# A change to a kernel

A Trainium2 kernel in raw Bass. Each change is traced through the code before it is run; then its result is given, and at the end why.

## The inputs

From the reference program:

~~~python
D_MODEL = 1024
BATCH = 1
SEQ = 1024
DEPTH = 2
GRID_W = 64
CTX_LEN = 256
HEAD_DIM = 64
ROPE_THETA = 10000.0
ROPE_PAIRS_PER_AXIS = HEAD_DIM // 4
QBLOCK = 128
WINDOW = 128
A_HEADS = 8
A_KV_HEADS = 2
B_HEADS = 4
B_V_DIM = 2 * HEAD_DIM
C_HEADS = 8
C_KV_HEADS = 2
N_BRANCHES = 3
A_WIDTH = A_HEADS * HEAD_DIM
B_WIDTH = B_HEADS * B_V_DIM
C_WIDTH = C_HEADS * HEAD_DIM
Q_SIZES = (A_HEADS * HEAD_DIM, B_HEADS * 2 * HEAD_DIM, C_HEADS * HEAD_DIM, N_BRANCHES * D_MODEL)
KV_SIZES = (A_KV_HEADS * HEAD_DIM, A_KV_HEADS * HEAD_DIM, B_HEADS * 2 * HEAD_DIM, B_HEADS * B_V_DIM,
            C_KV_HEADS * HEAD_DIM, C_KV_HEADS * HEAD_DIM)
Q_COLS = sum(Q_SIZES)
IN_COLS = Q_COLS + sum(KV_SIZES)
N_GROUPS = 4
EXPERTS_PER_GROUP = 8
N_EXPERTS = N_GROUPS * EXPERTS_PER_GROUP
TOP_K = 2
EXPERT_HIDDEN = D_MODEL // 2
N_MOD = 6
EPS = 1e-6
NEG_INF = -1e30
kernel_name = "hybrid_diffusion_backbone_ctx_prefix"
~~~

The reference program's inputs, by name, type and shape:

~~~text
x: float32 [1, 1024, 1024]
c: float32 [1, 1024]
ctx: float32 [1, 256, 1024]
c_ctx: float32 [1024]
w_ada: float32 [2, 1024, 6144]
b_ada: float32 [2, 6144]
w_in: float32 [2, 1024, 6144]
a_qnorm: float32 [2, 64]
a_knorm: float32 [2, 64]
b_qnorm: float32 [2, 64]
b_knorm: float32 [2, 64]
c_qnorm: float32 [2, 64]
c_knorm: float32 [2, 64]
lambda_q1: float32 [2, 64]
lambda_k1: float32 [2, 64]
lambda_q2: float32 [2, 64]
lambda_k2: float32 [2, 64]
b_subln: float32 [2, 128]
c_sink: float32 [2, 8]
w_branch_a: float32 [2, 512, 1024]
w_branch_b: float32 [2, 512, 1024]
w_branch_c: float32 [2, 512, 1024]
w_out: float32 [2, 1024, 1024]
w_router_group: float32 [2, 1024, 4]
w_router_expert: float32 [2, 1024, 32]
w_exp_gate: float32 [2, 32, 1024, 512]
w_exp_up: float32 [2, 32, 1024, 512]
w_exp_down: float32 [2, 32, 512, 1024]
~~~

## The kernel

This version passes the check below. Parts that the changes do not touch are left out, as marked.

~~~python
from collections import namedtuple
from contextlib import ExitStack
import math
import numpy as np
import concourse.bass as bass
from concourse import mybir
P = 128
F32 = mybir.dt.float32
F32R = mybir.dt.float32r
BF16 = mybir.dt.bfloat16
I32 = mybir.dt.int32
U32 = mybir.dt.uint32
# ... lines 13 to 16 left out
DEPTH, D, SEQ, CTX = 2, 1024, 1024, 256
T = SEQ + CTX
NT, NL = T // P, SEQ // P
KD = D // P
HD = 64
N_MOD = 6
# ... lines 23 to 27 left out
HALF = 256
# ... lines 29 to 31 left out
NG, EG, NE, EH = 4, 8, 32, 512
MAX_JOBS = (2 * T // P + NE) // 2 * 2
Y_COLS = 3 * 512
class Event:
    def __init__(self, sem, slots=0, unit=1):
        self.sem, self.slots, self.unit = sem, slots, unit
    def done(self, g):
        return (g + (1 + self.slots)) * self.unit
# ... lines 40 to 43 left out
def later(g, lag):
    return not isinstance(g, int) or g >= lag
def take_waits(eng, taken):
    eng.sem_inc(taken.sem, 1)
class Stage:
# ... lines 49 to 54 left out
    def sb(self, name, shape, dt=F32, ctx=None):
        return (ctx or self.ctx).enter_context(self.nc.sbuf_tensor(f"{self.name}_{name}", shape, dt))
    def ps(self, name, shape, ctx=None):
        return (ctx or self.ctx).enter_context(self.nc.psum_tensor(f"{self.name}_{name}", shape, F32))
# ... lines 59 to 64 left out
    def dma(self, name, slots=0):
        return Event(self.sem(name), slots, 16)
    def pool_dma(self, name):
        return Event(Stage.whole_kernel.enter_context(self.nc.semaphore(f"{self.name}_{name}")), 0, 16)
# ... lines 69 to 78 left out
                def _(sp):
                    for a, b in runs:
                        sp.sem_clear(range(a, b))
        return self.ctx.__exit__(*a)
def stage_modulation(nc, io, scr):
    GROUPS, STRIPS, RING = N_MOD * D // 2048, 4, 12
    with Stage(nc, "modulation") as st:
# ... lines 86 to 90 left out
        acc = [st.ps(f"mod_acc{b}", [P, 512]) for b in range(2)]
# ... lines 92 to 94 left out
        stored = [st.dma(f"mod_stored{b}") for b in range(2)]
        used = st.event("piece_used")
        add = st.event("mod_bias_added")
# ... lines 98 to 100 left out
        with nc.Block() as block:
            @block.sync
            def _(sp):
                sp.dma_start(cT[:, :, :], io["c_cols"]).then_inc(c_in.sem, 16)
                for g in range(GROUPS):
                    c0 = g * 2048
                    for k in range(KD):
                        i = g * KD + k
                        if later(i, RING):
                            sp.wait_ge(used.sem, used.done(i - RING))
                        sp.dma_start(w[i % RING][:, :], io["w_ada"][0, k * P:(k + 1) * P, c0:c0 + 2048]
                                     ).then_inc(w_in[i % RING].sem, 16)
            @block.scalar
            def _(act):
                act.wait_ge(c_in.sem, c_in.done(0))
                act.activation(sT[:, :, :], cT[:, :, :], ACT.Silu).then_inc(silu.sem, 1)
                for g in range(GROUPS):
                    for j in range(STRIPS):
                        act.dma_start(bias[32 * j:32 * j + 2, g, :],
                                      io["b_ada"][0, columns(g, j)].partition_broadcast(2)
                                      ).then_inc(b_in.sem, 16)
                for g in range(GROUPS):
                    act.wait_ge(add.sem, add.done(g * STRIPS + STRIPS - 1))
                    for j in range(STRIPS):
                        act.dma_start(scr["mod"][0, :, columns(g, j)],
                                      row[g % 2][32 * j:32 * j + 2, :]).then_inc(stored[g % 2].sem, 16)
                for b in range(2):
                    act.wait_ge(stored[b].sem, stored[b].done((GROUPS + 1 - b) // 2 * STRIPS - 1))
            @block.tensor
            def _(pe):
                pe.wait_ge(silu.sem, silu.done(0))
                for g in range(GROUPS):
                    if later(g, 2):
                        pe.wait_ge(add.sem, add.done((g - 2) * STRIPS + STRIPS - 1))
                    for k in range(KD):
                        i = g * KD + k
                        pe.wait_ge(w_in[i % RING].sem, w_in[i % RING].done(i // RING))
                        for j in range(STRIPS):
                            m = pe.matmul(acc[g % 2][32 * j:32 * j + 2, :], sT[:, k, :],
                                          w[i % RING][:, j * 512:(j + 1) * 512], start=(k == 0), stop=(k == KD - 1))
                        m.then_inc(used.sem, 1)
            @block.vector
            def _(dve):
                dve.wait_ge(b_in.sem, b_in.done(GROUPS * STRIPS - 1))
                for g in range(GROUPS):
                    dve.wait_ge(used.sem, used.done(g * KD + KD - 1))
                    if later(g, 2):
                        dve.wait_ge(stored[g % 2].sem, stored[g % 2].done((g // 2) * STRIPS - 1))
                    for j in range(STRIPS):
                        q = slice(32 * j, 32 * j + 2)
                        dve.tensor_tensor(row[g % 2][q, :], acc[g % 2][q, :], bias[q, g, :], ALU.add
                                          ).then_inc(add.sem, 1)
def mod_rows(scr, l, j, dst, eng):
    return eng.dma_start(dst, scr["mod"][l, :, j * D:(j + 1) * D].partition_broadcast(P))
# ... lines 155 to 160 left out
def stage_project(nc, io, scr, l, nq):
    with Stage(nc, f"project{l}") as st:
        ident = st.sb("ident", [P, P])
        hT = st.sb("hT", [P, 2, KD, T], F32R)
        with ExitStack() as inner:
            project_heads(nc, io, scr, l, nq, st, inner, ident, hT)
def project_heads(nc, io, scr, l, nq, st, inner, ident, hT):
    def sb(name, shape, dt=F32):
        return st.sb(name, shape, dt, inner)
# ... lines 170 to 174 left out
    square = [sb(f"square{b}", [P, HALF]) for b in range(2)]
    normed = [sb(f"normed{b}", [P, HALF]) for b in range(2)]
    by_cos = [sb(f"by_cos{b}", [P, HALF]) for b in range(2)]
    by_sin = [sb(f"by_sin{b}", [P, HALF]) for b in range(2)]
    turned = [sb(f"turned{b}", [P, HALF]) for b in range(2)]
    halves = [sb(f"halves{b}", [P, 4, 2, HD], F32R) for b in range(2)]
    staged = [sb(f"staged{b}", [P, 4, P], F32R) for b in range(2)]
    v_staged = [sb(f"v_staged{b}", [P, HALF]) for b in range(2)]
    stat = sb("head_stat", [P, 2, 4, 4])
    RING = 3
    rows = sb("mod_rows", [P, 2, D])
# ... lines 186 to 198 stand in the diff
    tab, w_hi, w_lo = st.event("rope_tables"), st.event("w_hi"), st.event("w_lo")
    mm, sq, ss, ms, rt, rs = (st.event("projected"), st.event("head_squares"), st.event("head_sums"),
                              st.event("head_mean_squares"), st.event("head_roots"), st.event("head_rstd"))
# ... lines 202 to 204 left out
    tr, ev, v_ev = st.event("head_transposed"), st.event("head_staged"), st.event("values_staged")
    qk_out = [st.dma(f"heads_stored{b}") for b in range(2)]
    v_out = [st.dma(f"values_stored{b}") for b in range(2)]
    NQ2, NT2 = 2 * nq, 2 * NT
    n_norm = 3 * NQ2 + NT2 + NT
# ... lines 210 to 216 left out
    def is_value(p, s):
        return isinstance(p, int) and (p == 5 or (p == 4 and s >= NT))
# ... lines 219 to 244 left out
    with nc.Block() as block:
        @block.sync
        def _(sp):
            def load_rows(who):
                for j in range(2):
                    sp.dma_start(rows[:, j, :], scr["mod"][l, who, j * D:(j + 1) * D].partition_broadcast(P)
                                 ).then_inc(rows_in.sem, 16)
            def load_x(t):
                if later(t, RING):
                    sp.wait_ge(ntr.sem, ntr.done(t - RING))
                sp.dma_start(xh[t % RING][:, :], stream_rows(io, scr, l, t)).then_inc(x_in[t % RING].sem, 16)
            def load(p, hf):
                if later(p * 2 + hf, 2):
                    sp.wait_ge(w_lo.sem, w_lo.done(p * 2 + hf - 2))
                sp.dma_start(w_raw[hf][:, :, :], w_in[:, :, ds((p * 2 + hf) * HALF, HALF)]
                             ).then_inc(raw_in[hf].sem, 16)
# ... lines 261 to 263 left out
            def store(p, s):
                g, b, t = first(p) + s, s % 2, tile_of(p, s)
                if is_value(p, s):
                    sp.wait_ge(v_ev.sem, v_ev.done(g - n_norm))
# ... lines 268 to 281 left out
            sp.dma_start(ident[:, :], io["k_ident"]).then_inc(const_in.sem, 16)
# ... lines 283 to 289 left out
            def body(p):
                for s in range(steps(p)):
                    if isinstance(p, int) and p == 0:
                        if s + RING < NT:
                            load_x(s + RING)
                        if s == NL - 2:
                            sp.wait_ge(nhd.sem, nhd.done(NL - 1))
                            load_rows(1)
                        if s in range(NQ2 - 2 * KD // 2, NQ2):
                            n = s - (NQ2 - 2 * KD // 2)
                            if n == 0:
                                sp.wait_ge(nlo.sem, nlo.done(NT - 1))
# ... lines 302 to 311 left out
            for b in range(2):
                sp.wait_ge(qk_out[b].sem, qk_out[b].done(n_norm // 2 - 1))
                sp.wait_ge(v_out[b].sem, v_out[b].done((3 * NT) // 2 - 1))
        @block.scalar
        def _(act):
            def split(p, hf):
                act.wait_ge(raw_in[hf].sem, raw_in[hf].done(p))
                if not isinstance(p, int) or p > 0:
                    act.wait_ge(mm.sem, mm.done(first(p - 1) + (hf + 1) * steps(p - 1) // 2 - 1))
                act.copy(w_split[hf][:, 0, :, :], w_raw[hf][:, :, :]).then_inc(w_hi.sem, 1)
            def stage_heads(p, s):
# ... lines 323 to 326 left out
                act.copy(staged[b][:, :, :], turn[b][:, :].rearrange("p (h n) -> p h n", h=4)).then_inc(ev.sem, 1)
            def round_heads(p, s):
# ... lines 329 to 332 left out
                act.copy(halves[b][:, :, 0, :], turned[b][:, :].rearrange("p (h d) -> p h d", h=4)
                         ).then_inc(hh.sem, 1)
            def norm(t):
                b = t % 2
                act.wait_ge(x_in[t % RING].sem, x_in[t % RING].done(t // RING))
                act.activation(x_square[:, :], xh[t % RING][:, :], ACT.Square,
                               accum_out=n_stat[:, b, 0:1]).then_inc(nsq.sem, 1)
                act.wait_ge(nms.sem, nms.done(t))
# ... lines 341 to 347 stand in the diff
                    g, b = first(p) + s, s % 2
                    if isinstance(p, int) and p == 0:
                        if s + 2 < NT:
                            norm(s + 2)
                        if s + 1 < NT:
# ... lines 353 to 358 left out
                    lag = exists(q) and not is_value(q, r)
                    if is_value(p, s):
                        q1, r1 = lagged(p, s - 1)
                        if not is_value(q1, r1):
                            round_heads(q1, r1)
                        if lag:
                            stage_heads(q, r)
                        act.wait_ge(mm.sem, mm.done(g))
                        if later(uses(p, s) - n_norm // 2, 1):
                            act.wait_ge(v_out[b].sem, v_out[b].done(uses(p, s) - n_norm // 2 - 1))
                        act.copy(v_staged[b][:, :], acc[s % 4][:, 0:HALF]).then_inc(v_ev.sem, 1)
                        continue
                    act.wait_ge(mm.sem, mm.done(g))
                    if later(g, 2):
                        act.wait_ge(ss.sem, ss.done(g - 2))
                    act.activation(square[b][:, :], acc[s % 4][:, 0:HALF], ACT.Square).then_inc(sq.sem, 1)
                    act.wait_ge(ms.sem, ms.done(g))
                    act.activation(stat[:, b, 2, :], stat[:, b, 1, :], ACT.Sqrt).then_inc(rt.sem, 1)
                    q1, r1 = lagged(p, s - 1)
                    if exists(q1):
                        round_heads(q1, r1)
# ... lines 380 to 387 left out
        def _(dve):
# ... lines 389 to 399 left out
            def norm(t):
                b, x = t % 2, xh[t % RING]
                if t == 0 or t == NL:
                    dve.wait_ge(rows_in.sem, rows_in.done(2 * (t // NL) + 1))
                    dve.tensor_scalar(rows[:, 1, :], rows[:, 1, :], 1.0, None, ALU.add).then_inc(plus1.sem, 1)
                    dve.wait_ge(plus1.sem, plus1.done(t // NL))
                dve.wait_ge(nsq.sem, nsq.done(t))
                dve.tensor_scalar(n_stat[:, b, 1:2], n_stat[:, b, 0:1], 1.0 / D, EPS, ALU.mult, ALU.add
# ... lines 408 to 413 left out
                dve.wait_ge(nsc.sem, nsc.done(t))
                dve.tensor_tensor(x[:, :], x[:, :], rows[:, 0, :], ALU.add).then_inc(nhd.sem, 1)
# ... lines 416 to 422 stand in the diff
                    g, b = first(p) + s, s % 2
                    if isinstance(p, int) and p == 0:
                        if s + 2 < NT:
                            norm(s + 2)
                        if s + 1 < NT:
# ... lines 428 to 437 left out
                    dve.wait_ge(sq.sem, sq.done(g))
                    dve.tensor_reduce(stat[:, b, 0, :], square[b][:, :].rearrange("p (h d) -> p h d", h=4),
                                      AX.X, ALU.add).then_inc(ss.sem, 1)
                    dve.wait_ge(ss.sem, ss.done(g))
                    dve.tensor_scalar(stat[:, b, 1, :], stat[:, b, 0, :], 1.0 / HD, EPS, ALU.mult, ALU.add
# ... lines 443 to 446 left out
                    dve.reciprocal(stat[:, b, 3, :], stat[:, b, 2, :]).then_inc(rs.sem, 1)
                    dve.wait_ge(rs.sem, rs.done(g))
                    if later(g, 2):
                        dve.wait_ge(sn.sem, sn.done(g - 2))
                    dve.tensor_tensor(normed[b][:, :].rearrange("p (h d) -> p h d", h=4),
                                      acc[s % 4][:, 0:HALF].rearrange("p (h d) -> p h d", h=4),
                                      stat[:, b, 3, :].unsqueeze(2).to_broadcast([P, 4, HD]), ALU.mult
                                      ).then_inc(y.sem, 1)
                    dve.wait_ge(y.sem, y.done(g))
                    if isinstance(g, int) and g == 0:
                        dve.wait_ge(tab.sem, tab.done(3 - 1))
# ... lines 458 to 465 left out
            split(0, 0)
            norm_lo(0)
# ... lines 468 to 475 stand in the diff
            def rest_of_heads(p, s):
                g, b = first(p) + s, s % 2
# ... lines 478 to 480 left out
            def body(p):
                for s in range(steps(p)):
                    q, r = lagged(p, s - 1)
                    if is_value(p, s):
                        if not is_value(q, r):
# ... lines 486 to 496 left out
                                                   table_of(kind, p, s, 1, h1 - h0)[:, :, half_ * 32:half_ * 32 + 32],
                                                   ALU.mult)
# ... lines 499 to 508 stand in the diff
            make_table(0)
            pool.wait_ge(tab.sem, tab.done(3 - 1))
            pairs(pool, body)
        @block.tensor
        def _(pe):
            def transposes(p, s):
                g, b = first(p) + s, s % 2
                pe.wait_ge(hl.sem, hl.done(g))
                pe.wait_ge(hh.sem, hh.done(g))
                if later(g, 2):
                    pe.wait_ge(ev.sem, ev.done(g - 2))
                for h in range(4):
                    m = pe.transpose(turn[b][:, h * P:(h + 1) * P],
                                     halves[b][:, h, :, :].rearrange("p c d -> p (c d)").bitcast(F32), ident[:, :])
# ... lines 523 to 532 stand in the diff
                    g, t, hf = first(p) + s, tile_of(p, s), s // (steps(p) // 2)
                    if isinstance(p, int) and p == 0:
                        if s + 1 < NT:
                            norm_transposes(s + 1)
                        elif s < NT:
                            pe.wait_ge(nlo.sem, nlo.done(s))
                    if t == 0:
                        pe.wait_ge(w_lo.sem, w_lo.done(p * 2 + hf))
                    if is_value(p, s) and g - n_norm >= 4:
                        pe.wait_ge(v_ev.sem, v_ev.done(g - n_norm - 4))
                    else:
                        if later(g, 4):
                            pe.wait_ge(y.sem, y.done(g - 4))
                    for i, (a, c) in enumerate(((0, 0), (0, 1), (1, 0))):
                        for k in range(KD):
                            m = pe.matmul(acc[s % 4][:, 0:HALF], hT[:, a, k, t * P:(t + 1) * P],
                                          w_split[hf][:, c, k, :], start=(i == 0 and k == 0),
                                          stop=(i == 2 and k == KD - 1))
                    m.then_inc(mm.sem, 1)
                    q, r = lagged(p, s - 2)
                    if exists(q) and not is_value(q, r):
                        transposes(q, r)
            pe.wait_ge(const_in.sem, const_in.done(0))
            norm_transposes(0)
            pairs(pe, body)
SCORE_SCALE = HD ** -0.5
class Step:
    def __init__(self, t, banded):
        self.t = t
        if t >= NL:
# ... lines 563 to 578 left out
def attend_gqa(nc, io, scr, l, nq, st, shared, banded, first=None, before_it=None):
# ... lines 580 to 582 left out
    ident, keys, queries, values, probs, probsT, out, stat, scores, acc, halves, halves_out = (
# ... lines 584 to 621 left out
    def gpsimd(pool):
        if clear_results:
            pool.memset(zeros[:, :], 0.0).then_inc(zeroed.sem, 1)
            pool.wait_ge(zeroed.sem, zeroed.done(0))
            with pool.Fori(NE, MAX_JOBS) as j:
                pool.dma_start(scr["ye"][ds(j * P, P), :], zeros[:, :]).then_inc(cleared.sem, 16)
            pool.wait_ge(cleared.sem, cleared.done(MAX_JOBS - NE - 1))
    def loads(sp):
        def load(i, b):
# ... lines 631 to 645 left out
            sp.dma_start(values[b][:, :, :], scr["v"].rearrange("(t p) n -> p t n", p=P)[
                :, :, ds(v_col + (i // 2) * HD, HD)]).then_inc(v_in[b].sem, 16)
        def store(i, b):
            sp.wait_ge(yd.sem, yd.done(i * NS + (b + 1) * nq - 1))
            sp.dma_start(scr["y"][0:nq * P, :].rearrange("(t p) n -> p t n", p=P)[
                :, :, ds(y_col + (i * 2 + b) * HD, HD)], out[b][:, :, :]).then_inc(y_out[b].sem, 16)
        return load, store
    def sync_first(sp):
        load, _ = loads(sp)
# ... lines 655 to 840 left out
class NextModulation:
    STRIPS, COLS, PIECES, RING = 4, 96, 4, 2
    def __init__(self, io, scr, l, st):
        self.io, self.scr, self.l = io, scr, l
# ... lines 845 to 851 left out
        self.sum, self.stored = st.event("mod_row_ready"), st.dma("mod_stored")
# ... lines 853 to 900 left out
def attend_b(nc, io, scr, l, nq, st, shared, before_it):
    NH, VD = 4, 2 * HD
    ident = shared.ident
# ... lines 904 to 914 left out
    scores, acc = shared.scores, shared.acc
# ... lines 916 to 967 left out
        load_kv, load_q, _ = loads(sp)
# ... lines 969 to 1180 left out
            def _(sp):
                sp.dma_start(shared.ident[:, :], io["k_ident"]).then_inc(shared.const_in.sem, 16)
                a.sync_first(sp)
                b.sync_first(sp)
                a.sync(sp)
                c.sync_first(sp)
                b.sync(sp)
                c.sync(sp)
                for part in (a, b, c):
                    part.sync_last(sp)
            @block.tensor
            def _(pe):
                for part in (a, b, c):
                    part.tensor(pe)
            @block.scalar
            def _(act):
                a.scalar(act)
                if b.mod:
                    b.mod.silus(act)
                b.scalar(act)
                c.scalar(act)
            @block.vector
            def _(dve):
                for part in (a, b, c):
                    part.vector(dve)
            @block.gpsimd
            def _(pool):
                b.gpsimd(pool)
                a.gpsimd(pool)
def stage_merge(nc, io, scr, l, nq):
    KB = 4
# ... lines 1212 to 1215 left out
    with Stage(nc, f"merge{l}") as st:
        ident = st.sb("ident", [P, P])
        hT = st.sb("hT", [P, 2, KD, 512], F32R)
# ... lines 1219 to 1221 left out
        square = st.sb("square", [P, 512])
# ... lines 1223 to 1225 left out
        gate = [st.sb(f"gate{b}", [P, 512]) for b in range(3)]
        part = st.sb("part", [P, 512])
        m_sum = st.sb("m_sum", [P, 512])
        m_split = st.sb("m_split", [P, 2, 512], F32R)
        acc = st.ps("acc", [P, 6, 512])
# ... lines 1231 to 1234 left out
        y_in = [st.dma(f"y_loaded{i}") for i in range(4)]
        w_in = [st.dma(f"w_loaded{b}") for b in range(3)]
        sq, ss, ms, rt, rs, nr, gn = (st.event(n) for n in (
# ... lines 1238 to 1243 left out
        for _, n in chunks:
# ... lines 1245 to 1263 left out
        with nc.Block() as block:
# ... lines 1265 to 1360 left out
            def _(dve):
# ... lines 1362 to 1383 left out
                def rest_of_y(c, number, i, j):
                    dve.wait_ge(yh.sem, yh.done(number))
                    to = yT[:, :, j * KB:(j + 1) * KB, i * P:(i + 1) * P]
                    dve.tensor_tensor(to[:, 1], turn[number % 2][:, :].rearrange("p (j n) -> p j n", n=P),
                                      to[:, 0].bitcast(F32), ALU.subtract).then_inc(yl.sem, 1)
                def body(c, f):
                    w = chunks[c][1] * P
                    for b in range(3):
# ... lines 1392 to 1413 left out
                        dve.tensor_tensor(m_sum[:, 0:w], m_sum[:, 0:w], part[:, 0:w], ALU.add).then_inc(sm.sem, 1)
# ... lines 1415 to 1430 left out
            def _(pe):
# ... lines 1432 to 1446 left out
                def turn_y(c, number, i, j):
                    if j == 1:
                        pe.wait_ge(gn.sem, gn.done(i_of[c] + i))
                    else:
                        pe.wait_ge(y_in[i].sem, y_in[i].done(c))
# ... lines 1452 to 1494 left out
def stage_experts(nc, io, scr, l, nq, out):
    with Stage(nc, f"experts{l}") as st:
        ident = st.sb("ident", [P, P])
        jobs, starts = (st.sb(n, [1, MAX_JOBS], I32) for n in ("jobs", "starts"))
        more_pairs = st.sb("more_pairs", [1, 1], I32)
        r = Routing(
            st.sb("small", [P, N_SMALL]), st.sb("token", [P, NT], I32),
# ... lines 1502 to 1504 left out
            st.sb("row_of", [P, nq, 2], I32), st.sb("weight", [P, 2, nq]))
        scat = st.pool_dma("token_of_filled")
        with ExitStack() as weights:
            raw = [st.sb(f"raw_{n}", [P, 2, 2048], F32, weights) for n in ("gate", "up")]
            raw_in = [[st.dma(f"raw_{n}{half}_loaded") for half in range(2)] for n in ("gate", "up", "down")]
# ... lines 1510 to 1519 stand in the diff
    RAW = 4
    w_raw = [sb(f"w_raw{b}", [P, D]) for b in range(RAW)]
    w = sb("w_out", [P, 2, KD, D], F32R)
    gate, shift, scale = sb("gate_in_rows", [P, 2, D]), sb("shift_rows", [P, 2, D]), sb("scale_rows", [P, 2, D])
    wr = sb("w_router", [P, KD, N_ROUTE])
    mT = [sb(f"mT{b}", [P, 2, KD, P], F32R) for b in range(2)]
    x = [sb(f"x_tile{b}", [P, D]) for b in range(2)]
    o = [sb(f"x1_tile{b}", [P, D]) for b in range(2)]
    h = [sb(f"h_tile{b}", [P, D]) for b in range(2)]
    hT = [sb(f"hT_tile{b}", [P, KD, P]) for b in range(2)]
    square = sb("square", [P, D])
    stat = sb("norm_stat", [P, 2, 4])
    acc = [st.ps(f"out_acc{b}", [P, D], inner) for b in range(2)]
    acc_t = st.ps("hT_acc", [P, D], inner)
# ... lines 1534 to 1548 left out
    const_in, rows_in = st.dma("router_loaded"), st.dma("mod_rows_loaded")
    w_in = [st.dma(f"w_loaded{b}") for b in range(RAW)]
    m_in, x_in = ([st.dma(f"{n}{b}") for b in range(2)] for n in ("mT_loaded", "x_loaded"))
# ... lines 1552 to 1554 left out
    sq, ms, rt, rs, plus1, sc, hd, tr, cp, lm, lc = (st.event(n) for n in (
# ... lines 1556 to 1563 left out
    with nc.Block() as block:
        @block.sync
        def _(sp):
            def load(p, b):
# ... lines 1568 to 1575 left out
                sp.dma_start(x[b][:, :], stream_rows(io, scr, l, t)).then_inc(x_in[b].sem, 16)
# ... lines 1577 to 1585 left out
            sp.dma_start(ident[:, :], io["k_ident"]).then_inc(const_in.sem, 16)
            sp.dma_start(wr[:, :, :], io["w_router"][l]).then_inc(const_in.sem, 16)
            mod_rows(scr, l, 2, gate[:, :, :], sp).then_inc(rows_in.sem, 16)
            mod_rows(scr, l, 3, shift[:, :, :], sp).then_inc(rows_in.sem, 16)
            mod_rows(scr, l, 4, scale[:, :, :], sp).then_inc(rows_in.sem, 16)
# ... lines 1591 to 1597 left out
            for n in range(2):
                for half in range(2):
                    sp.dma_start(raw[n][:, half, :], expert_half(io, l, slice(0, 1), n, half)
                                 ).then_inc(raw_in[n][half].sem, 16)
        @block.gpsimd
        def _(pool):
            def scatter(t):
                pool.wait_ge(rb.sem, rb.done(t * NB + NB - 1))
                for c in range(2):
                    pool.indirect_dma_start(
                        out=scr["token_of"], out_offset=bass.IndirectOffsetOnAxis(
                            ap=row_first[:, t, c:c + 1].bitcast(U32), axis=0),
                        in_=r.token[:, t:t + 1], in_offset=None).then_inc(scat.sem, 16)
            def body(p, who):
                for b in range(2):
                    t = p * 2 + b
                    pool.wait_ge(hd.sem, hd.done(t))
                    pool.dma_start(scr["h2"][ds(t * P, P), :], h[b][:, :]).then_inc(h_out[b].sem, 16)
                    if later(t, 2):
                        scatter(t - 2)
            pool.memset(zeros[:, :], 0).then_inc(zeroed.sem, 1)
            pool.wait_ge(zeroed.sem, zeroed.done(0))
            pool.dma_start(scr["token_of"].rearrange("(p j) o -> p (j o)", p=P), zeros[:, :]
                           ).then_inc(filled.sem, 16)
            pool.wait_ge(filled.sem, filled.done(0))
            pool.wait_ge(route_in.sem, route_in.done(2))
            for p in range(nq // 2):
                body(p, 0)
            scatter(nq - 2)
            scatter(nq - 1)
            for b in range(2):
                pool.wait_ge(h_out[b].sem, h_out[b].done(nq // 2 - 1))
        @block.scalar
        def _(act):
            def copy(t, b):
                act.wait_ge(tr.sem, tr.done(t))
                if later(t, 2):
                    act.wait_ge(lm.sem, lm.done(t - 2))
                act.copy(hT[b][:, :, :], acc_t[:, :].rearrange("p (k n) -> p k n", k=KD)).then_inc(cp.sem, 1)
            def body(p, who):
                for b in range(2):
                    t = p * 2 + b
                    if not isinstance(t, int) or t > 0:
                        copy(t - 1, 1 - b)
                    act.wait_ge(ad.sem, ad.done(t))
                    act.dma_start(scr["x1"][ds(t * P, P), :], o[b][:, :]).then_inc(x1_out[b].sem, 16)
                    act.activation(square[:, :], o[b][:, :], ACT.Square,
                                   accum_out=stat[:, b, 0:1]).then_inc(sq.sem, 1)
                    act.wait_ge(ms.sem, ms.done(t))
                    act.activation(stat[:, b, 2:3], stat[:, b, 1:2], ACT.Sqrt).then_inc(rt.sem, 1)
            for k in range(KD):
                act.wait_ge(w_in[k % RAW].sem, w_in[k % RAW].done(k // RAW))
                act.copy(w[:, 0, k, :], w_raw[k % RAW][:, :]).then_inc(wh.sem, 1)
            pairs(act, body)
            copy(nq - 1, 1)
            act.wait_ge(ra.sem, ra.done(nq * NA - 1))
            act.activation(r.g_soft[:, :, :], r.g_rel[:, :, :], ACT.Exp).then_inc(soft.sem, 1)
            act.activation(r.rel_exp[:, :], r.rel[:, :], ACT.Exp).then_inc(soft.sem, 1)
            for b in range(2):
                act.wait_ge(x1_out[b].sem, x1_out[b].done(nq // 2 - 1))
        @block.vector
        def _(dve):
# ... lines 1660 to 1718 left out
            def body(p, who):
                for b in range(2):
# ... lines 1721 to 1724 left out
                    dve.tensor_tensor(o[b][:, :], acc[b][:, :], gate[:, who, :], ALU.mult).then_inc(gd.sem, 1)
                    dve.wait_ge(gd.sem, gd.done(t))
                    dve.wait_ge(x_in[b].sem, x_in[b].done(p))
# ... lines 1728 to 1730 left out
                    dve.wait_ge(sq.sem, sq.done(t))
# ... lines 1732 to 1740 left out
                    dve.scalar_tensor_tensor(out=h[b][:, :], in0=o[b][:, :], scalar=stat[:, b, 3:4],
                                             in1=scale[:, who, :], op0=ALU.mult, op1=ALU.mult).then_inc(sc.sem, 1)
                    dve.wait_ge(sc.sem, sc.done(t))
                    dve.tensor_tensor(h[b][:, :], h[b][:, :], shift[:, who, :], ALU.add).then_inc(hd.sem, 1)
# ... lines 1745 to 1750 left out
            dve.wait_ge(rows_in.sem, rows_in.done(2))
            dve.tensor_scalar(scale[:, :, :], scale[:, :, :], 1.0, None, ALU.add).then_inc(plus1.sem, 1)
# ... lines 1753 to 1765 left out
        def _(pe):
# ... lines 1767 to 1825 left out
            with pe.Fori(2, NL // 2) as p:
                body(p, 0)
            if nq > NL:
                body(NL // 2, 1)
            transposes(nq - 1, 1)
            products(nq - 1, 1)
            ranks(nq - 2, 0)
            ranks(nq - 1, 1)
def expert_half(io, l, e, n, half):
# ... lines 1835 to 1841 stand in the diff
    GATE, UP, DOWN = range(3)
    PASSES = ((0, 0), (1, 0), (0, 1))
    lo, hi = NE // 2, MAX_JOBS // 2
    w = [sb(f"w_{n}", [P, 2, 2, 2048], F32R) for n in ("gate", "up", "down")]
    index = [sb(f"index{b}", [P, 1], I32) for b in range(2)]
    x = [sb(f"rows{b}", [P, D]) for b in range(2)]
# ... lines 1848 to 1850 left out
    hT = sb("hiddenT", [P, 2, HK, P], F32R)
    y = [sb(f"result{b}", [P, D]) for b in range(2)]
    acc_x = st.ps("rowsT_acc", [P, D], inner)
    acc_g, acc_u = st.ps("gate_acc", [P, EH], inner), st.ps("up_acc", [P, EH], inner)
    acc_h = st.ps("hiddenT_acc", [P, EH], inner)
    acc_y = st.ps("result_acc", [P, D], inner)
    i_in, x_in = ([st.pool_dma(f"{n}{b}") for b in range(2)] for n in ("index_loaded", "rows_gathered"))
# ... lines 1858 to 1861 left out
    xt, xh, xl, gm, um, dm, sg, hm, ht, hh, hl, yd = (st.event(n) for n in (
# ... lines 1863 to 1885 left out
    def wait_split(eng, n, half, g):
        if n == DOWN and half == 1:
            eng.wait_ge(w_lo_pool.sem, w_lo_pool.done(g))
        elif n == DOWN:
            eng.wait_ge(w_lo[n].sem, w_lo[n].done(g))
        else:
            eng.wait_ge(w_lo[n].sem, w_lo[n].done(g * 2 + half))
    with nc.Block() as block:
        @block.sync
        def _(sp):
            sp.wait_ge(x_in[0].sem, x_in[0].done(0))
            for half in range(2):
                sp.dma_start(raw[DOWN][:, half, :], expert_half(io, l, slice(0, 1), DOWN, half)
                             ).then_inc(raw_in[DOWN][half].sem, 16)
            n_pairs = load_count(sp)
            def load(n, g):
                e = sp.value_load(jobs[0:1, ds(g, 1)], min_val=0, max_val=NE - 1)
                for half in range(2):
                    wait_split(sp, n, half, g - 1)
                    sp.dma_start(raw[n][:, half, :], expert_half(io, l, ds(e, 1), n, half)
                                 ).then_inc(raw_in[n][half].sem, 16)
            def body(i, last):
                for b in range(2):
                    g = i * 2 + b
                    if not (last and b):
                        load(GATE, g + 1)
                        load(UP, g + 1)
# ... lines 1913 to 1918 stand in the diff
                if later(i, 1):
                    pool.wait_ge(x_in[b].sem, x_in[b].done(i - 1))
# ... lines 1921 to 1932 left out
                ).then_inc(x_in[b].sem, 16)
# ... lines 1934 to 1942 left out
            pool.wait_ge(scat.sem, scat.done(2 * nq - 1))
            gather(0, 0, 0)
            gather(1, 1, 0)
            n_pairs = load_count(pool)
            pairs(pool, n_pairs, body)
        @block.scalar
        def _(act):
            def split(n, g):
                if later(g, 1):
                    act.wait_ge(products[n].sem, products[n].done(g - 1))
                for half in range(2):
                    act.wait_ge(raw_in[n][half].sem, raw_in[n][half].done(g))
                    act.copy(w[n][:, 0, half, :], raw[n][:, half, :]).then_inc(w_hi[n].sem, 1)
            def rows_hi(g):
# ... lines 1957 to 1959 left out
                act.copy(xT[:, 0, :, :], acc_x[:, :].rearrange("p (k n) -> p k n", n=P)).then_inc(xh.sem, 1)
            def result(g, b, i):
# ... lines 1962 to 1964 left out
                act.copy(y[b][:, :], acc_y[:, :]).then_inc(yd.sem, 1)
                act.wait_ge(yd.sem, yd.done(g))
                act.dma_start(scr["ye"][ds(g * P, P), :], y[b][:, :]).then_inc(y_out[b].sem, 16)
            def body(i, last):
                for b in range(2):
# ... lines 1970 to 1981 left out
                    act.copy(hT[:, 0, :, :], acc_h[:, :].rearrange("p (k n) -> p k n", n=P)).then_inc(hh.sem, 1)
# ... lines 1983 to 1986 left out
            n_pairs = load_count(act)
            pairs(act, n_pairs, body)
            result(n_pairs * 2 - 1, 1, n_pairs - 1)
            for b in range(2):
                act.wait_ge(y_out[b].sem, y_out[b].done(n_pairs - 1))
            take_waits(act, ended)
        @block.vector
        def _(dve):
# ... lines 1995 to 1999 left out
            def count_jobs():
# ... lines 2001 to 2025 left out
                dve.tensor_copy(more_pairs[:, :], pairs_f[:, 0:1]).then_inc(counted.sem, 1)
# ... lines 2027 to 2043 left out
            def weights():
# ... lines 2045 to 2055 left out
            def rows_lo(g):
                dve.wait_ge(xh.sem, xh.done(g))
                dve.tensor_tensor(xT[:, 1, :, :], acc_x[:, :].rearrange("p (k n) -> p k n", n=P),
                                  xT[:, 0, :, :].bitcast(F32), ALU.subtract).then_inc(xl.sem, 1)
            def body(i, last):
                for b in range(2):
# ... lines 2062 to 2073 left out
                    dve.tensor_tensor(hT[:, 1, :, :], acc_h[:, :].rearrange("p (k n) -> p k n", n=P),
                                      hT[:, 0, :, :].bitcast(F32), ALU.subtract).then_inc(hl.sem, 1)
# ... lines 2076 to 2080 left out
            n_pairs = load_count(dve)
# ... lines 2082 to 2085 left out
        def _(pe):
            def transpose_rows(g, b, i):
                pe.wait_ge(x_in[b].sem, x_in[b].done(i))
# ... lines 2089 to 2116 left out
            def body(i, last):
                for b in range(2):
# ... lines 2119 to 2133 left out
                    for k in range(HK):
                        m = pe.transpose(acc_h[:, k * P:(k + 1) * P], hidden[:, k * P:(k + 1) * P], ident[:, :])
                    m.then_inc(ht.sem, 1)
            transpose_rows(0, 0, 0)
# ... lines 2138 to 2201 stand in the diff
    col = np.tile(np.arange(GRID_W, dtype=np.float32), rows)
    freqs = np.float32(THETA) ** (-np.arange(HD // 4, dtype=np.float32) / np.float32(HD // 4))
    ang = np.concatenate([row[:, None] * freqs, col[:, None] * freqs], axis=-1).astype(np.float32)
    cos, sin = np.cos(ang), np.sin(ang)
    rope = np.zeros((NL + 1, P, 2, HD), np.float32)
    rope[:NL, :, 0] = np.concatenate([cos, cos], -1).reshape(NL, P, HD)
    rope[:NL, :, 1] = np.concatenate([-sin, sin], -1).reshape(NL, P, HD)
    rope[NL, :, 0] = 1.0
# ... lines 2210 to 2232 left out
def build(nc, io, out, upto=99):
    scr = {n: nc.dram_tensor(n, list(s), dt).ap() for n, s, dt in (
        ("mod", (DEPTH, 2, N_MOD * D), F32),
        ("hT", (2, P, KD, T), F32),
        ("qk", (QK_SLOTS, P, T), F32),
        ("v", (T, V_COLS), F32),
        ("y", (T, Y_COLS), F32),
# ... lines 2240 to 2247 left out
        nq = NT if l < DEPTH - 1 else NL
# ... lines 2249 to 2267 left out
    arrays, io = {}, {}
# ... lines 2269 to 2271 left out
        io[name] = nc.dram_tensor(f"in_{name}_dram", a.shape, mybir.dt.from_np(a.dtype), kind="ExternalInput").ap()
# ... lines 2273 to 2276 left out
~~~

## The check

Each version is built for the chip and then run in the instruction-level simulator with its race detector on. The run must end, and the outputs must be finite and agree with the reference within bounds. A version can fail by a data race, a semaphore race, a deadlock, NaN or inf, wrong values, a read of memory that it has not written, or a refusal by the build. The simulator fills memory that was never written with NaN and refuses most reads of bytes that still belong to an earlier tile.

## Change 1, to the kernel above

~~~diff
--- before.py
+++ after.py
@@ -186,13 +186,14 @@
     xh = [sb(f"x_tile{b}", [P, D]) for b in range(RING)]
     x_square = sb("x_square", [P, D])
     n_stat = sb("norm_stat", [P, 2, 4])
-    acc_h = st.ps("hT_acc", [P, D], inner)
+    acc_h = [st.ps(f"hT_acc{b}", [P, D], inner) for b in range(2)]
     const_in, rows_in = st.dma("ident_loaded"), st.dma("mod_rows_loaded")
     x_in = [st.dma(f"x_loaded{b}") for b in range(RING)]
     nsq, nms, nrt, nrs, plus1, nsc, nhd, ntr, nhi, nlo = (st.event(n) for n in (
         "squares", "mean_square", "root", "rstd", "scale_plus_1", "scaled", "h_ready", "h_transposed",
         "hT_hi", "hT_lo"))
-    acc = [st.ps(f"proj_acc{b}", [P, 512], inner) for b in range(4)]
+    banks = [st.ps(f"proj_acc{b}", [P, 512], inner) for b in range(2)]
+    acc = [banks[b % 2][:, b // 2 * HALF:(b // 2 + 1) * HALF] for b in range(4)]
     turn = [st.ps(f"turn_acc{b}", [P, 512], inner) for b in range(2)]
     raw_in = [st.dma(f"w_in_loaded{b}") for b in range(2)]
     tab_in, more_in, hT_out = st.dma("rope_loaded"), st.dma("gains_loaded"), st.dma("hT_stored")
@@ -341,7 +342,7 @@
                 act.activation(n_stat[:, b, 2:3], n_stat[:, b, 1:2], ACT.Sqrt).then_inc(nrt.sem, 1)
             def norm_hi(t):
                 act.wait_ge(ntr.sem, ntr.done(t))
-                act.copy(hT[:, 0, :, t * P:(t + 1) * P], acc_h[:, :].rearrange("p (k n) -> p k n", k=KD)
+                act.copy(hT[:, 0, :, t * P:(t + 1) * P], acc_h[t % 2][:, :].rearrange("p (k n) -> p k n", k=KD)
                          ).then_inc(nhi.sem, 1)
             def body(p):
                 for s in range(steps(p)):
@@ -416,7 +417,7 @@
             def norm_lo(t):
                 dve.wait_ge(nhi.sem, nhi.done(t))
                 to = hT[:, :, :, t * P:(t + 1) * P]
-                dve.tensor_tensor(to[:, 1], acc_h[:, :].rearrange("p (k n) -> p k n", k=KD),
+                dve.tensor_tensor(to[:, 1], acc_h[t % 2][:, :].rearrange("p (k n) -> p k n", k=KD),
                                   to[:, 0].bitcast(F32), ALU.subtract).then_inc(nlo.sem, 1)
             def body(p):
                 for s in range(steps(p)):
@@ -468,8 +469,9 @@
             pairs(dve, body)
         @block.gpsimd
         def _(pool):
-            def make_table(n):
-                for which, d0, g0, w in ((0, 0, 0, HD), (1, 0, HD // 2, HD // 2), (1, HD // 2, 0, HD // 2)):
+            TABLE_PARTS = ((0, 0, 0, HD), (1, 0, HD // 2, HD // 2), (1, HD // 2, 0, HD // 2))
+            def make_table(n, parts=TABLE_PARTS):
+                for which, d0, g0, w in parts:
                     pool.tensor_tensor(table[:, n, :, which, d0:d0 + w], rope[:, :, which, d0:d0 + w],
                                        gain[:, n, g0:g0 + w].unsqueeze(1).to_broadcast([P, NL + 1, w]), ALU.mult
                                        ).then_inc(tab.sem, 1)
@@ -499,10 +501,12 @@
                     o.then_inc(sn.sem, 1)
                     if exists(q):
                         rest_of_heads(q, r)
-                    if isinstance(p, int) and p == 0 and s in range(2, 2 + 5):
-                        if s == 2:
+                    if isinstance(p, int) and p == 0 and s >= NQ2 - 12:
+                        i = s - (NQ2 - 12)
+                        if i == 0:
                             pool.wait_ge(more_in.sem, more_in.done(4))
-                        make_table(s - 1)
+                        for part in range(i * 15 // 12, (i + 1) * 15 // 12):
+                            make_table(1 + part // 3, TABLE_PARTS[part % 3:part % 3 + 1])
                 if isinstance(p, int) and p == 0:
                     pool.wait_ge(tab.sem, tab.done(6 * 3 - 1))
             pool.wait_ge(tab_in.sem, tab_in.done(1))
@@ -523,10 +527,10 @@
                 m.then_inc(tr.sem, 1)
             def norm_transposes(t):
                 pe.wait_ge(nhd.sem, nhd.done(t))
-                if later(t, 1):
-                    pe.wait_ge(nlo.sem, nlo.done(t - 1))
+                if later(t, 2):
+                    pe.wait_ge(nlo.sem, nlo.done(t - 2))
                 for k in range(KD):
-                    m = pe.transpose(acc_h[:, k * P:(k + 1) * P], xh[t % RING][:, k * P:(k + 1) * P], ident[:, :])
+                    m = pe.transpose(acc_h[t % 2][:, k * P:(k + 1) * P], xh[t % RING][:, k * P:(k + 1) * P], ident[:, :])
                 m.then_inc(ntr.sem, 1)
             def body(p):
                 for s in range(steps(p)):
@@ -1510,10 +1514,14 @@
             with ExitStack() as inner:
                 output_and_route(nc, io, scr, l, nq, st, inner, ident, r, scat, raw, raw_in)
             raw.append(st.sb("raw_down", [P, 2, 2048], F32, weights))
+            gate = st.sb("gate_rows", [P, 2, D], F32, weights)
+            gate_in, x1_in = st.dma("gate_loaded"), [st.dma(f"x1_loaded{n}") for n in range(3)]
+            x1 = [raw[t // 4][:, t // 2 % 2, t % 2 * D:(t % 2 + 1) * D] for t in range(nq)]
             with ExitStack() as inner:
-                run_experts(nc, io, scr, l, nq, st, inner, ident, jobs, starts, more_pairs, r, scat, raw, raw_in)
-        with ExitStack() as inner:
-            combine(nc, io, scr, l, nq, st, inner, r.row_of, r.weight, out)
+                run_experts(nc, io, scr, l, nq, st, inner, ident, jobs, starts, more_pairs, r, scat, raw, raw_in,
+                            gate, gate_in, x1, x1_in)
+            with ExitStack() as inner:
+                combine(nc, io, scr, l, nq, st, inner, r.row_of, r.weight, gate, gate_in, x1, x1_in, out)
 def output_and_route(nc, io, scr, l, nq, st, inner, ident, r, scat, raw, raw_in):
     def sb(name, shape, dt=F32):
         return st.sb(name, shape, dt, inner)
@@ -1835,7 +1843,8 @@
     w = io[("w_exp_gate", "w_exp_up", "w_exp_down")[n]]
     rows = w.shape[2] // 2
     return w[l, e, half * rows:(half + 1) * rows, :].rearrange("o (k p) n -> p (o k) n", p=P)
-def run_experts(nc, io, scr, l, nq, st, inner, ident, jobs, starts, more_pairs, r, scat, raw, raw_in):
+def run_experts(nc, io, scr, l, nq, st, inner, ident, jobs, starts, more_pairs, r, scat, raw, raw_in,
+                gate, gate_in, x1, x1_in):
     def sb(name, shape, dt=F32):
         return st.sb(name, shape, dt, inner)
     HK = EH // P
@@ -1913,6 +1922,11 @@
                     if not isinstance(g, int) or g > 0:
                         load(DOWN, g)
             pairs(sp, n_pairs, body)
+            mod_rows(scr, l, 5, gate[:, :, :], sp).then_inc(gate_in.sem, 16)
+            for t in range(nq):
+                if t % 2 == 0:
+                    wait_split(sp, t // 4, t // 2 % 2, n_pairs * 2 - 1)
+                sp.dma_start(x1[t], scr["x1"][t * P:(t + 1) * P, :]).then_inc(x1_in[t // 4].sem, 16)
         @block.gpsimd
         def _(pool):
             def gather(g, b, i):
@@ -2138,64 +2152,46 @@
             n_pairs = load_count(pe)
             pairs(pe, n_pairs, body)
             down(n_pairs * 2 - 1)
-def combine(nc, io, scr, l, nq, st, inner, row_of, weight, out):
-    SLOTS = 4
-    gate = st.sb("gate_rows", [P, 2, D], F32, inner)
-    x = [st.sb(f"x{b}", [P, D], F32, inner) for b in range(SLOTS)]
-    y = [[st.sb(f"y{c}_{b}", [P, D], F32, inner) for b in range(SLOTS)] for c in range(2)]
-    rows_in = st.dma("gate_loaded")
-    x_in = [st.dma(f"x1_loaded{b}") for b in range(SLOTS)]
-    y_in = [[st.pool_dma(f"y{c}_gathered{b}") for b in range(SLOTS)] for c in range(2)]
-    stored = [st.dma(f"x2_stored{b}") for b in range(SLOTS)]
+def combine(nc, io, scr, l, nq, st, inner, row_of, weight, gate, gate_in, x1, x1_in, out):
+    y = [[st.sb(f"y{c}_{t}", [P, D], F32, inner) for t in range(nq)] for c in range(2)]
+    y_in = [[st.pool_dma(f"y{c}_gathered{t}") for t in range(nq)] for c in range(2)]
+    stored = st.dma("x2_stored")
     m1, m2, m3, m4 = (st.event(n) for n in ("first_weighted", "second_added", "gated", "x2_ready"))
     with nc.Block() as block:
-        @block.sync
-        def _(sp):
-            mod_rows(scr, l, 5, gate[:, :, :], sp).then_inc(rows_in.sem, 16)
-            for t in range(nq):
-                b = t % SLOTS
-                if later(t, SLOTS):
-                    sp.wait_ge(m4.sem, m4.done(t - SLOTS))
-                sp.dma_start(x[b][:, :], scr["x1"][t * P:(t + 1) * P, :]).then_inc(x_in[b].sem, 16)
         @block.gpsimd
         def _(pool):
             for t in range(nq):
-                b = t % SLOTS
-                if later(t, SLOTS):
-                    pool.wait_ge(m2.sem, m2.done(t - SLOTS))
-                if later(t, SLOTS):
-                    pool.wait_ge(stored[b].sem, stored[b].done(t // SLOTS - 1))
                 for c in range(2):
                     pool.indirect_dma_start(
-                        out=y[c][b][:, :], out_offset=None, in_=scr["ye"],
+                        out=y[c][t][:, :], out_offset=None, in_=scr["ye"],
                         in_offset=bass.IndirectOffsetOnAxis(ap=row_of[:, t, c:c + 1].bitcast(U32), axis=0)
-                    ).then_inc(y_in[c][b].sem, 16)
-        @block.vector
-        def _(dve):
-            dve.wait_ge(rows_in.sem, rows_in.done(0))
-            for t in range(nq):
-                b, who = t % SLOTS, t // NL
-                dve.wait_ge(y_in[0][b].sem, y_in[0][b].done(t // SLOTS))
-                dve.wait_ge(y_in[1][b].sem, y_in[1][b].done(t // SLOTS))
-                dve.tensor_scalar(y[0][b][:, :], y[0][b][:, :], weight[:, 0, t:t + 1], None, ALU.mult
-                                  ).then_inc(m1.sem, 1)
-                dve.wait_ge(m1.sem, m1.done(t))
-                dve.scalar_tensor_tensor(out=y[0][b][:, :], in0=y[1][b][:, :], scalar=weight[:, 1, t:t + 1],
-                                         in1=y[0][b][:, :], op0=ALU.mult, op1=ALU.add).then_inc(m2.sem, 1)
-                dve.wait_ge(m2.sem, m2.done(t))
-                dve.tensor_tensor(y[0][b][:, :], y[0][b][:, :], gate[:, who, :], ALU.mult).then_inc(m3.sem, 1)
-                dve.wait_ge(m3.sem, m3.done(t))
-                dve.wait_ge(x_in[b].sem, x_in[b].done(t // SLOTS))
-                dve.tensor_tensor(y[0][b][:, :], y[0][b][:, :], x[b][:, :], ALU.add).then_inc(m4.sem, 1)
+                    ).then_inc(y_in[c][t].sem, 16)
         @block.scalar
         def _(act):
             for t in range(nq):
-                b = t % SLOTS
-                act.wait_ge(m4.sem, m4.done(t))
+                act.wait_ge(y_in[0][t].sem, y_in[0][t].done(0))
+                act.activation(y[0][t][:, :], y[0][t][:, :], ACT.Copy, scale=weight[:, 0, t:t + 1]).then_inc(m1.sem, 1)
+        @block.vector
+        def _(dve):
+            dve.wait_ge(gate_in.sem, gate_in.done(0))
+            for t in range(nq):
+                dve.wait_ge(y_in[1][t].sem, y_in[1][t].done(0))
+                dve.wait_ge(m1.sem, m1.done(t))
+                dve.scalar_tensor_tensor(out=y[0][t][:, :], in0=y[1][t][:, :], scalar=weight[:, 1, t:t + 1],
+                                         in1=y[0][t][:, :], op0=ALU.mult, op1=ALU.add).then_inc(m2.sem, 1)
+                dve.wait_ge(m2.sem, m2.done(t))
+                dve.tensor_tensor(y[0][t][:, :], y[0][t][:, :], gate[:, t // NL, :], ALU.mult).then_inc(m3.sem, 1)
+                dve.wait_ge(m3.sem, m3.done(t))
+                if t % 4 == 0:
+                    dve.wait_ge(x1_in[t // 4].sem, x1_in[t // 4].done(min(4, nq - t) - 1))
+                dve.tensor_tensor(y[0][t][:, :], y[0][t][:, :], x1[t], ALU.add).then_inc(m4.sem, 1)
+        @block.sync
+        def _(sp):
+            for t in range(nq):
+                sp.wait_ge(m4.sem, m4.done(t))
                 dst = out[0, t * P:(t + 1) * P, :] if l == DEPTH - 1 else scr["x2"][t * P:(t + 1) * P, :]
-                act.dma_start(dst, y[0][b][:, :]).then_inc(stored[b].sem, 16)
-            for b in range(SLOTS):
-                act.wait_ge(stored[b].sem, stored[b].done((nq - 1 - b) // SLOTS))
+                sp.dma_start(dst, y[0][t][:, :]).then_inc(stored.sem, 16)
+            sp.wait_ge(stored.sem, stored.done(nq - 1))
 def host_constants():
     rows = SEQ // GRID_W
     row = np.repeat(np.arange(rows, dtype=np.float32), GRID_W)
~~~

### Trace

**Step 1. The hunks in order.**
- `project_heads` allocation: `acc_h` becomes two [P, 1024] PSUM tensors. `acc` becomes four 256-column views of two banks.
- Scalar `norm_hi` and vector `norm_lo`: they read `acc_h[t % 2]`.
- gpsimd `make_table`: takes `parts`. Tables 1 to 5 are built over the last 12 steps of p = 0.
- Tensor `norm_transposes`: writes `acc_h[t % 2]`. Its wait moves from `nlo.done(t - 1)` to `nlo.done(t - 2)`.
- `stage_experts`: adds `gate`, `gate_in`, `x1_in` and the `x1` views of `raw`. `combine` now sits inside `weights`.
- `run_experts` sync: loads `gate` and `x1` after its loop.
- `combine`: `y` has one tile per t, `stored` is one semaphore, the first weighting moves to scalar, stores move to sync.

**Step 2. PSUM space.** `acc_h` takes 2 × 4096 B = 4 banks, `banks` 2 and `turn` 2. That is 8 of 8 banks. The views are `acc[0]` = bank 0 columns 0–255, `acc[1]` = bank 1 columns 0–255, `acc[2]` = bank 0 columns 256–511, and `acc[3]` = bank 1 columns 256–511. A matmul output of 256 fp32 stays in one bank.

**Step 3. Does `start` on `acc[2]` damage `acc[0]`?** The Trainium skill's PSUM page says the first matmul clears written-bits over the whole bank, not data. Groups are issued one after another on the tensor engine, so group g-2 has issued its last matmul before group g starts. No group is left open, and the values stand.

**Step 4. Shared banks on head steps.** Matmul g shares a bank with group g-2, while its own wait is `y.done(g - 4)`. At step g-1 the tensor engine ran `transposes` for g-3, which waits `hl.done(g-3)`. On gpsimd, `rest_of_heads` for g-3 runs in step g-2, after `o.then_inc(sn.sem, 1)`. That product needs `normed` of g-2, hence `y` of g-2 (its exact wait line is left out). If so, head steps are ordered per bank.

**Step 5. Shared banks on value steps.** For p = 5, matmul g waits `v_ev.done(g - n_norm - 4)`, and there are no transposes once the lagged heads have run out. Scalar's `act.copy(v_staged[b]..., acc[s % 4]...)` for g-2 reads the same bank and is not waited on. The Trainium skill's PSUM page asks for semaphores by bank × quadrant, so this pair is exposed. In time, the copy would usually finish under group g-1's 24 matmuls. It is a possible bank conflict, late in the stage.

**Step 6. Reuse of `acc_h`.** `norm_transposes(t)` overwrites `acc_h[t % 2]`, last read by `norm_hi(t-2)` and then `norm_lo(t-2)`. `nlo.done(t - 2)` covers both, because `norm_lo` waits `nhi`. For t = 2 the wait is `nlo` ≥ 1, and for t = 9 it is `nlo` ≥ 8. The overwrite is safe.

**Step 7. What else did the old wait order?** In tensor `body`, step s of p = 0 does this:
`if s + 1 < NT: norm_transposes(s + 1)`
`elif s < NT: pe.wait_ge(nlo.sem, nlo.done(s))`
Then the matmuls read `hT[:, a, k, t * P:(t + 1) * P]` with t = s and a = 0, 1. The old `norm_transposes(s + 1)` waited `nlo.done(s)`, so tile s of `hT` was complete. The new one waits `nlo.done(s - 1)`, and for s = 0 it waits on no `nlo` at all. The explicit wait in the `elif` is reached only at s = 9. Does another wait stand in for it?

**Step 8. First trip, s = 0.** Before `body` the tensor engine runs `norm_transposes(0)`, which waits `nhd` ≥ 1. Then `norm_transposes(1)` waits `nhd` ≥ 2, since `later(1, 2)` is false. Next is `t == 0`, with `w_lo.done(0)`, value 1. `later(0, 4)` is false. The matmuls follow.

On vector the prologue ends `split(0, 0)`, `norm_lo(0)`, `pairs(dve, body)`. `body` begins its own norms at `norm(s + 2)` = `norm(2)`, so `norm(1)` belongs to the prologue lines before `split(0, 0)`. Both `nhd` = 2 and `w_lo` = 1 can therefore be reached before `norm_lo(0)` writes `to[:, 1]`, the low half of tile 0. The matmuls with a = 1 read exactly those bytes.

The high half, written by scalar `norm_hi(0)`, has no tensor-engine wait either: `nhi` appears only in `norm_lo`. Nothing orders these accesses.

**Step 9. Middle trip, s = 5.** `norm_transposes(6)` waits `nhd` ≥ 7 and `nlo` ≥ 5. Vector's body at s = 4 issues `norm(6)`, which makes `nhd` = 7, and only afterwards `norm_lo(5)`, which makes `nlo` = 6. Matmul 5 may then start with tile 5 unfinished. The remaining wait is `y.done(1)`, and the lagged transposes reach only heads 2, through pool's wait on `y` of 3. Vector issues that `y` in its body at s = 3, before `norm_lo(5)`. No path covers it.

**Step 10. Last such trips.** At s = 8, `norm_transposes(9)` gives `nlo` ≥ 8, while tile 8 needs 9. At s = 9 the `elif` gives `nlo` ≥ 10, which closes that tile and everything after it. The gap spans s = 0 to 8.

**Step 11. Table parts.** i runs 0 to 11. `range(i*15//12, (i+1)*15//12)` yields parts 0 through 14 once each, so tables 1 to 5 with 3 parts each. Layer 0 starts at s = 8 and layer 1 at s = 4. The total is 3 + 15 = 18 increments, which matches `tab.done(6 * 3 - 1)`. `more_in` is waited at i = 0.

**Step 12. `x1` in `raw`.** For t = 0..9, tiles go to `raw[0]`, `raw[1]`, then `raw[2]` half 0, two tiles per half. `wait_split(..., n_pairs * 2 - 1)` stands before each even t and covers the last split read of that half. Loads in flight when the block ends land in `raw` and `gate`, which `weights` still holds during `combine`.

**Step 13. `combine`.** `x1_in[0]` is waited at 64 after four loads, and `x1_in[2]` at 32 after two, so only full totals are used. `stored` is waited once, at nq × 16. Scalar waits `y_in[0][t]`, and vector waits `y_in[1][t]` and `m1.done(t)`. The removed slot waits belonged to slots that are no longer reused. The scalar operand [P, 1] as `scale` is an allowed form. `y` is 80 KiB beside 48 KiB of `raw` and 8 KiB of `gate`.

**Step 14. Weighing.** The unordered write and read of `hT` tile 0 comes first, in the first projection of layer 0, and no schedule supplies the missing order. The race is the direct fault. The value-step bank sharing is later and less certain. The forecast is a data race between vector's `norm_lo` (and scalar's `norm_hi`) and the projection matmuls.

Verdict before the run: it fails with a data race (chance of passing: 4 in 100).

### Result

The version failed with a data race.

~~~text
RaceCondition: Single-core race (core 0)
READ(project0_hT) without proper synchronization with prior op WRITE(project0_hT) which is Activation instruction #31, but this READ is only synchronized with Activation instructions through #30.
Prior Instruction I-733 : ACT TensorCopy wait:S[project0_h_transposed]>=1 out=[dt.float32r@project0_hT_set:[[20480, 128], [1280, 8], [1, 128]]] in=[dt.float32@project0_hT_acc0_set:[[1024, 128], [1, 1024]]]  update:S[project0_hT_hi]++1
Current Instruction I-3803 :  PE Matmult wait:S[project0_w_lo]>=1 out=[dt.float32@project0_proj_acc0_set:[[512, 128], [1, 256]]] in=[dt.float32r@project0_w_split0_set:[[4096, 128], [1, 256]], dt.float32r@project0_hT_set:[[20480, 128], [1, 128]]] start_tensor_calc=True stop_tensor_calc=False tile_size=(128, 128) tile_position=(0, 0) 
~~~

## Trying a fix

Steps 7 and 8 found it: ACT I-733, instruction #31, is `norm_hi(0)`; PE I-3803 is tile 0's first matmul, synchronized through #30. Each matmul group needs `nlo.done(s)` after the early transposes. The bank sharing of step 5 likewise needs waits at distance 2.

~~~diff
--- before.py
+++ after.py
@@ -539,13 +539,13 @@
                         if s + 1 < NT:
                             norm_transposes(s + 1)
-                        elif s < NT:
+                        if s < NT:
                             pe.wait_ge(nlo.sem, nlo.done(s))
                     if t == 0:
                         pe.wait_ge(w_lo.sem, w_lo.done(p * 2 + hf))
-                    if is_value(p, s) and g - n_norm >= 4:
-                        pe.wait_ge(v_ev.sem, v_ev.done(g - n_norm - 4))
+                    if is_value(p, s) and g - n_norm >= 2:
+                        pe.wait_ge(v_ev.sem, v_ev.done(g - n_norm - 2))
                     else:
-                        if later(g, 4):
-                            pe.wait_ge(y.sem, y.done(g - 4))
+                        if later(g, 2):
+                            pe.wait_ge(y.sem, y.done(g - 2))
                     for i, (a, c) in enumerate(((0, 0), (0, 1), (1, 0))):
                         for k in range(KD):
~~~

`nlo` ≥ s + 1 follows `norm_hi(s)` and `norm_lo(s)`, so both halves of tile s are complete, while transposes of s + 1 still go first. Waiting on `y` or `v_ev` of g - 2 separates users of a shared bank. The new risk is a cycle if left-out scalar work looks ahead by two value steps. Table waits on vector and the enlarged `combine` were hidden by the first failure. Both seem sound in the printed lines. Chance of passing: 77 in 100.

The patched version passed the check.

The pass confirms that the patched version is ordered and agrees with the reference; it was not run on a chip. It cures the `hT` fault. "Each matmul group needs `nlo.done(s)`" is too wide: the wait serves the groups with p = 0 and s < NT. The same run carried the waits at distance 2, so neither part is proven alone. Given up is, on value steps, the tensor engine's lead of up to four groups over the readers of `acc`. On head steps, if step 4 holds, matmul g already came after `y` of g - 2, so the new `y` wait takes nothing there. The scalar look-ahead was a guess at left-out lines.

## Why change 1 failed

Before the change, `norm_transposes(s + 1)` waited `nlo.done(s)` for the sake of `acc_h`, and that wait also told the tensor engine that tile s of `hT` was complete. The rule is in the Trainium skill's overview: engines order only through semaphores, and unsynchronised access is a real hazard. A chip could therefore multiply unfinished `hT`.

The trace in hindsight. The forecast was right. Steps 7 and 8 decided it and hold. Steps 9 and 10 recount correctly for layer 0, but the run stopped earlier. In layer 1 `steps(0)` is 16, so s = 8 begins the second half with tile 0 again, which is already complete; step 10's "tile 8 needs 9" does not hold there, and the gap ends at s = 7 (`tile_of` itself is left out). Step 4 leans on left-out gpsimd waits, and its argument does not reach g = 2, where no group g-3 exists. There `norm_transposes(3)` supplies the order, because its `nhd.done(3)` comes from `norm(3)`, which vector issues after its `y` wait of step 0. Step 8 infers the place of `norm(1)`. Step 5's second fault, a value matmul sharing a bank with the unfinished copy of g-2, follows from the printed waits but no run showed it. It starts already at g = n_norm + 2, in p = 4. The patched version does not have it: it waits `v_ev.done(g - n_norm - 2)`.

To carry over. When a buffer is doubled and its reuse wait moves from t - 1 to t - 2, list every other access on that engine that the old wait ordered, here the matmul's read of `hT`, and check that each is still ordered by some wait from the first trip.
